# Transformer forward pass with sparse, windowed, gated linear and cross attention

A Trainium2 kernel in raw Bass, and a series of changes to it. Each change is traced through the code, then its result is given.

The kernel runs a stack of attention, MLP, gated-linear, cross-attention and feed-forward stages on one core, with every engine programmed separately and ordered by semaphores. Weights arrive as numbered units in a ring of four slots: the sync engine loads `raw`, the scalar engine makes the high part `wh`, GpSimd makes the low part `wl`, and the tensor engine multiplies and raises `unit_used`. Plain products rotate through PSUM banks 0 to 3, which the vector engine empties and counts in `evac`. Norms pass from `squares` on the scalar engine to `square_sum` on the tensor engine, then through `root`, the vector engine's scaling and `gains`. Each call of `attention` loops over four groups, with scores in banks 0 to 3 and the transposed group output in banks 0 and 1, from which the vector engine fills `ah` and `al`.

## The inputs

The reference program's inputs, by name, type and shape:

~~~text
x: float32 [1, 512, 1024]
c: float32 [1, 1024]
positions: int32 [1, 512]
ada_w: float32 [2, 1024, 6144]
ada_b: float32 [2, 6144]
norm_g: float32 [2, 4, 1024]
nsa_w_in: float32 [1, 1024, 2608]
nsa_w_out: float32 [1, 1024, 1024]
nsa_cmp_pe: float32 [1, 2, 32, 64]
nsa_phi_w1: float32 [1, 2, 2048, 256]
nsa_phi_b1: float32 [1, 2, 256]
nsa_phi_w2: float32 [1, 2, 256, 64]
nsa_phi_b2: float32 [1, 2, 64]
swa_w_in: float32 [1, 1024, 1280]
swa_w_out: float32 [1, 1024, 1024]
swa_sinks: float32 [1, 16]
mlp_w_up: float32 [2, 1024, 4096]
mlp_w_down: float32 [2, 4096, 1024]
mem_2: float32 [1, 256, 1024]
norm_mix_w_2: float32 [1, 1024]
w_in_2: float32 [1, 1024, 2064]
pool_w_2: float32 [1, 4, 128, 128]
pool_scale_2: float32 [1, 512]
gk_w2_2: float32 [1, 16, 256]
gk_b_2: float32 [1, 256]
gla_norm_w_2: float32 [1, 128]
w_out_2: float32 [1, 1024, 1024]
norm_xattn_w_2: float32 [1, 1024]
norm_mem_w_2: float32 [1, 1024]
xattn_wq_2: float32 [1, 1024, 1024]
xattn_wkv_2: float32 [1, 1024, 2048]
xattn_wo_2: float32 [1, 1024, 1024]
norm_ffn_w_2: float32 [1, 1024]
ffn_w_up_2: float32 [1, 1024, 5632]
ffn_conv_w_2: float32 [1, 3, 5632]
ffn_conv_b_2: float32 [1, 5632]
ffn_w_down_2: float32 [1, 2816, 1024]
norm_final_w_2: float32 [1024]
~~~

## The kernel

This version passes the check below. Parts that the changes do not touch are left out, as marked.

~~~python
from contextlib import ExitStack
import concourse.bass as bass
import numpy as np
from concourse import mybir
F32 = mybir.dt.float32
F32R = mybir.dt.float32r
I32 = mybir.dt.int32
ALU = mybir.AluOpType
ACT = mybir.ActivationFunctionType
X = mybir.AxisListType.X
P = 128
D = 1024
S = 512
DC = D // P
SC = S // P
HD = 64
HEADS = D // HD
GROUPS = 4
NCMP = (S - 32) // 16 + 1
MEM = 256
MC = MEM // P
KB = 1024
NEG = -1.0e30
RING = 4
UNITS_NSA_IN = 21
UNITS_PHI = 8
UNITS_OUT = 8
UNITS_MLP = 64
UNITS_SWA_IN = 11
UNITS_MIX_IN = 17
UNITS_KV = 16
UNITS_Q = 8
FF_CHUNKS = 22
FF_GROUPS = (8, 8, 6)
UNITS_FFN = 2 * FF_CHUNKS + 8 * len(FF_GROUPS)
STAGES = (("nsa_in", UNITS_NSA_IN), ("phi", UNITS_PHI), ("nsa_out", UNITS_OUT), ("mlp0", UNITS_MLP),
# ... lines 37 to 39 left out
FIRST = {}
# ... lines 41 to 44 left out
UNITS = _n
SMALL = (("ones", P), ("ident", P), ("diag", P), ("prev", P), ("cmp_add", SC * P),
# ... lines 47 to 51 left out
COL = {}
# ... lines 53 to 56 left out
SMALL_COLS = _n
class Count:
    def __init__(self, sem, start=0):
        self.sem, self.base, self.turn, self.per, self.inner = sem, start, None, 0, 0
    def add(self, n=1):
        self.inner += n
        return self.now()
    def now(self, ahead=0):
        if self.turn is None:
            return self.base + self.inner + ahead
        return self.turn * self.per + (self.base + self.inner + ahead)
    def enter(self, turn, per):
        self.base += self.inner
        self.turn, self.per, self.inner = turn, per, 0
    def leave(self, turns):
        assert self.inner == self.per, f"{self.sem}: {self.inner} in a turn, not {self.per}"
        self.base += self.per * turns
        self.turn, self.inner = None, 0
# ... lines 75 to 85 left out
def build(nc, src, out):
    ctx = ExitStack()
    sb0 = (nc.sbuf_base + 63) // 64 * 64
    def at(name, kib, shape, dt=F32):
        return nc.alloc_sbuf_tensor_at(name, shape, dt, offset=sb0 + int(kib * KB))
    def sem(name):
        return ctx.enter_context(nc.semaphore(name))
    def scratch(name, shape):
        return nc.dram_tensor(name, shape, F32, kind="Internal").ap()
    ps = ctx.enter_context(nc.psum_tensor("ps", [P, 8, S], F32))
# ... lines 96 to 118 left out
    def small(name):
        a, b = COL[name]
        return sm[:, a:b]
# ... lines 122 to 170 left out
    gl2 = at("gl2", w0 + 30, [P, 2, S])
    qd = at("qd", w0 + 34, [P, 2, S])
    kd = at("kd", w0 + 38, [P, 2, S])
    ke = at("ke", w0 + 42, [P, 2, S])
    ken = at("ken", w0 + 46, [P, SC, 2 * P])
    stt = at("stt", w0 + 50, [P, 8, 2, P])
    sct = at("sct", w0 + 58, [P, 2, 4, 2, HD])
    dec = at("dec", w0 + 62, [P, 2, 8])
    pd = at("pd", w0 + 62.5, [P, S])
    pe2 = at("pe2", w0 + 64.5, [P, S])
    me = at("me", w0, [P, DC, MEM])
    mh = at("mh", w0 + 8, [P, DC, MEM], F32R)
    ml = at("ml", w0 + 16, [P, DC, MEM], F32R)
    xk = at("xk", w0 + 24, [P, DC, MEM])
    xv = at("xv", w0 + 32, [P, MC, D])
    xq = at("xq", w0 + 40, [P, DC, S])
    xp = at("xp", w0 + 56, [P, 2, MEM])
    xt = at("xt", w0 + 58, [P, 2, MC, S])
    xs = at("xs", w0 + 66, [P, 16, 4])
# ... lines 190 to 202 left out
    ada_used = sem("ada_used")
    ada_sum = sem("ada_sum")
    ada_read = sem("ada_read")
    setup_done = sem("setup_done")
    ang_done = sem("ang_done")
    trig_made = sem("trig_made")
    trig_kept = sem("trig_kept")
    trig_in = sem("trig_in")
    x_new = sem("x_new")
    y_new = sem("y_new")
    sq_made = sem("sq_made")
    sq_used = sem("sq_used")
    std_made = sem("std_made")
    t_made = sem("t_made")
    high_made = sem("high_made")
    a_ready = sem("a_ready")
    rot_made = sem("rot_made")
    rot_kept = [sem(f"rot_kept{i}") for i in range(2)]
    kc_made = sem("kc_made")
    v_made = sem("v_made")
    v_kept = [sem(f"v_kept{i}") for i in range(2)]
    c_kept = sem("c_kept")
    x2_in = [sem(f"x2_in{i}") for i in range(2)]
# ... lines 226 to 280 left out
    TAU = 2 * float(np.pi)
# ... lines 282 to 284 left out
    ROUND = 1.5 * 2 ** 23
    PI_IN = float(np.nextafter(np.float32(np.pi), np.float32(0)))
    V_STEPS = {"nsa": 127, "swa": 51}
    ROT_DMAS, ROT_DMAS_SWA, V_DMAS = (16, 16), (16, 8), (4, 4)
    def kv_place(n, pair):
        return (2, 3, 6, 7)[2 * (n % 2) + n // 4], n // 2 % 2 * 256 + pair * P
    A_READY = {k: DC * i for i, k in enumerate(("nsa_in", "mlp0", "swa_in", "mlp1", "mix_in", "xq", "mem", "ffn"))}
    BANKS_MIX_OUT = FIRST["xq"] - 4 + 4
    FFN_BLOCKS = (("up", 0), ("up", 1), ("down", 0), ("up", 2), ("down", 1), ("down", 2))
    SCALE = HD ** -0.5
    def works(ncmp, branches):
        return [("cmp", 0, i) for i in range(ncmp)] + [(b, j, i) for b in branches for j in range(4) for i in range(SC)]
    NSA = dict(works=works(SC, (0, 1)), window=False, base=0, turns=0, sink=False)
    SWA = dict(works=works(0, (0,)), window=True, base=GROUPS * len(NSA["works"]), turns=GROUPS, sink=True)
    def keys_of(att, i):
        return (max(i - 1, 0) if att["window"] else 0), i + 1
    MLP_BLOCKS = (("up", 0), ("up", 1), ("down", 0), ("up", 2), ("down", 1), ("up", 3), ("down", 2), ("down", 3))
    block = ctx.enter_context(nc.Block())
    @block.sync
    def _(sp):
# ... lines 305 to 307 left out
        def units(a, b):
            def one(u, slot):
                if not isinstance(u, int) or u >= RING:
                    sp.wait_ge(lo_done, u - (RING - 1))
                sp.dma_start(raw[:, slot].rearrange("p k m -> p (k m)"),
                             src["units"][bass.ds(u, 1)].rearrange("a p n -> p (a n)")).then_inc(raw_in[slot], 16)
            over_units(sp, a, b, one)
        def group_loads(att, g, first):
            n, ncmp = len(att["works"]), len(att["works"]) % 16
            def after(work):
                if not first:
                    sp.wait_ge(pv_made, g * n + (att["base"] + work - n))
                elif att["base"]:
                    sp.wait_ge(pv_made, att["base"])
# ... lines 322 to 355 left out
        for r in range(2):
            sp.wait_ge(rot_kept[r], 16 * ROT_DMAS[r])
            sp.wait_ge(v_kept[r], 16 * V_DMAS[r])
        sp.wait_ge(vb_clear, 1)
        group_loads(NSA, 0, True)
# ... lines 361 to 366 left out
        for r in range(2):
            sp.wait_ge(rot_kept[r], 16 * (ROT_DMAS[r] + ROT_DMAS_SWA[r]))
        sp.wait_ge(v_kept[0], 16 * (V_DMAS[0] + GROUPS))
        group_loads(SWA, 0, True)
        with sp.Fori(1, GROUPS) as g:
# ... lines 372 to 380 left out
    def _(pool):
        def low(u, slot):
            pool.wait_ge(hi_done, u + 1)
            nc.gpsimd.tensor_tensor(wl[:, slot], raw[:, slot], wh[:, slot].bitcast(F32), ALU.subtract).then_inc(lo_done, 1)
        over_units(pool, 0, UNITS, low)
    @block.tensor
    def _(pe):
        done = [0]
        def bank_free(n):
            if not isinstance(n, int) or n >= RING:
                pe.wait_ge(evac, n - (RING - 1))
# ... lines 392 to 399 left out
        def products_t(bank, slot, high, low, tokens, ready=None):
# ... lines 401 to 409 left out
            return mm
        def gemm(first, count, high, low, turned=False, tokens=S, ks=DC, ready=None, each=1):
            n0 = done[0] - first
            def one(u, slot):
                n = u + n0
                bank = (slot + n0) % RING
                bank_free(n)
                pe.wait_ge(lo_done, u + 1)
                if turned:
                    mm = products_t(bank, slot, high, low, tokens, ready)
                else:
                    mm = products(ps[:, bank, 0:tokens], slot, high, low, ks=ks, ready=ready)
                mm.then_inc(unit_used, 1)
            over_units(pe, first, first + count, one)
            done[0] += count
# ... lines 425 to 432 left out
        def square_sums(tokens=S):
            for c in range(DC):
                square_sum(c, tokens)
        def gemm_squared(first, high, low, ready=None, ks=DC):
            for c in range(DC):
                gemm(first + c, 1, high, low, ready=ready, ks=ks)
                if c:
                    square_sum(c - 1)
            square_sum(DC - 1)
        def ada(part):
            pe.wait_ge(ada_used, 8 * (part + 1))
            for m in range(8):
                mm = nc.tensor.matmul(ps[:, 6 + part % 2, m:m + 1], acc[:, m * P:(m + 1) * P], small("ones")[:, 0:1],
                                      start=True, stop=True)
            mm.then_inc(ada_sum, 1)
        def attention(att):
            works, base, n = att["works"], att["base"], len(att["works"])
            ncmp = n % 16
            pe.wait_ge(evac, done[0])
            def group(g):
                w0 = g * n + base
                def score(w):
                    kind, j, i = works[w]
                    t = slice(i * P, (i + 1) * P)
                    bank = w % 4
                    if w >= 4:
                        pe.wait_ge(p_made, w0 + (w - 3))
                    elif w < 2:
                        pe.wait_ge(o_split, 2 * (g + att["turns"]))
                    if kind == "cmp":
                        if w == 0:
                            pe.wait_ge(kcs_in, (g + 1) * 16)
                            for h in range(4):
                                pe.wait_ge(q_in[h], (g + (att["turns"] + 1)) * 16)
                        for h in range(4):
                            for part in range(2):
                                mm = nc.tensor.matmul(ps[:, bank, 32 * h:32 * h + 32], qs[:, h, t], kcs[:, part],
                                                      start=part == 0, stop=part == 1)
                    else:
                        if i == 0 and j == 0:
                            pe.wait_ge(k_in[kind], (g + (att["turns"] + 1)) * 16)
                        if i == 0 and w < 16 and not ncmp:
                            pe.wait_ge(q_in[j], (g + (att["turns"] + 1)) * 16)
                        a, b = keys_of(att, i)
                        width = (b - a) * P
# ... lines 478 to 499 left out
                def value(w):
# ... lines 501 to 508 left out
                    else:
                        if i == 0 and j == 0:
                            pe.wait_ge(vv_in[kind], (g + (att["turns"] + 1)) * 16)
                        a, b = keys_of(att, i)
                        for m in range(b - a):
# ... lines 514 to 521 left out
                    turn(w)
                    if w:
                        value(w - 1)
                value(n - 1)
                pe.wait_ge(o_added, w0 + n)
                for f in range(2):
                    for i in range(SC):
                        mm = nc.tensor.transpose(ps[:, f, i * P:(i + 1) * P], og[:, i, f * P:(f + 1) * P], small("ident"))
                    mm.then_inc(o_turned, 1)
            with pe.Fori(0, GROUPS) as g:
                group(g)
        def mlp(name, hid0, layer):
            u = FIRST[name]
            for b, (what, grp) in enumerate(MLP_BLOCKS):
                if what == "up":
                    gemm(u, 8, ah, al, ready=(a_ready, A_READY[name]))
                else:
                    pe.wait_ge(hid_made, hid0 + 8 * (grp + 1))
                    if b == 7:
                        gemm_squared(u, hh[:, grp % 2], hl[:, grp % 2])
                    else:
                        gemm(u, 8, hh[:, grp % 2], hl[:, grp % 2])
                if layer == 0 and b < 6:
                    ada(6 + b)
                u += 8
# ... lines 547 to 554 left out
        for m in range(4):
            n = done[0]
            bank_free(n)
            for half in range(2):
# ... lines 559 to 562 left out
                products(ps[:, n % RING, 0:4 * NCMP], v % RING, xb_h, xb_l, k0=8 * half,
                         first=half == 0, last=half == 1).then_inc(unit_used, 1)
            done[0] += 1
        w2 = small("w2").rearrange("p (k c d) -> p k c d", k=2, c=2)
        pe.wait_ge(h1_made, 4)
        for c in range(2):
            mm = nc.tensor.matmul(ps[0:HD, 4, 0:4 * NCMP], w2[:, 0, c], h1[:, 0, c], start=c == 0, stop=c == 1)
        for g in range(GROUPS):
            for c in range(2):
                mm = nc.tensor.matmul(ps[0:NCMP, 5, g * HD:(g + 1) * HD], h1[:, 1, c, g * NCMP:(g + 1) * NCMP],
                                      w2[:, 1, c], start=c == 0, stop=c == 1)
        mm.then_inc(comp_made, 1)
        pe.wait_ge(comp_ready, 1)
        attention(NSA)
        pe.wait_ge(o_split, 8)
        gemm_squared(FIRST["nsa_out"], ah, al)
        square_sums()
        mlp("mlp0", 0, 0)
        square_sums()
        gemm(FIRST["swa_in"], 10, ah, al, ready=(a_ready, A_READY["swa_in"]))
        gemm(FIRST["swa_in"] + 10, 1, ah, al, turned=True)
        attention(SWA)
        pe.wait_ge(o_split, 16)
        gemm_squared(FIRST["swa_out"], ah, al)
        square_sums()
        mlp("mlp1", 32, 1)
        square_sums()
        gemm(FIRST["mix_in"], 13, ah, al, ready=(a_ready, A_READY["mix_in"]))
        gemm(FIRST["mix_in"] + 13, 4, ah, al, turned=True)
        pe.wait_ge(evac, done[0] - 16)
        for c in range(2):
            mm = nc.tensor.matmul(ps[:, 6 + c], small("gk_w2")[0:16, c * P:(c + 1) * P], lo_g[:], start=True, stop=True)
# ... lines 595 to 677 left out
        for what, grp in FFN_BLOCKS:
# ... lines 679 to 682 left out
            else:
                pe.wait_ge(hid_made, 64 + sum(FF_GROUPS[:grp + 1]))
                if grp == 2:
                    gemm_squared(u, hh[:, grp % 2], hl[:, grp % 2], ks=n)
# ... lines 687 to 690 left out
    def _(dve):
# ... lines 692 to 698 left out
        def mark(ins):
            ins.then_inc(v_step, 1)
            return chain.add()
        def link(ins):
            dve.wait_ge(v_step, mark(ins))
        def rms(slot, tokens=S):
            stds[0] += 1
            dve.wait_ge(std_made, stds[0])
            link(v.reciprocal(rs[:, slot, 0:tokens], rs[:, slot, 0:tokens]))
# ... lines 708 to 724 left out
            def scaled(c):
                v.tensor_tensor(tt[:, c % 3, 0:tokens], src_t[:, c], rs[:, 1, 0:tokens], ALU.mult).then_inc(t_made, 1)
# ... lines 727 to 736 left out
        def bank():
            b = banks[0] % RING
            banks[0] += 1
            units[0] += 1
            dve.wait_ge(unit_used, units[0])
            return ps[:, b]
        def banks_loop(count, one, steps=0):
            with dve.Fori(0, count // RING) as it:
                chain.enter(it, steps)
                for j in range(RING):
                    dve.wait_ge(unit_used, it * RING + (units[0] + j + 1))
                    one(it * RING + j, j, ps[:, (banks[0] + j) % RING])
                chain.leave(count // RING)
            banks[0] += count
            units[0] += count
# ... lines 752 to 760 left out
        for half in range(2):
# ... lines 762 to 767 left out
            link(v.tensor_scalar(ang[:, 3], ang[:, 3], half * TAU / 4, PI_IN, ALU.add, ALU.min))
            v.tensor_scalar(ang[:, 5 - half], ang[:, 3], -PI_IN, None, ALU.max).then_inc(ang_done, 1)
        def ada_read_out(part):
            dve.wait_ge(ada_sum, part + 1)
            link(v.tensor_tensor(mod[:, 8 * part:8 * part + 8], ps[:, 6 + part % 2, 0:8],
                                 small("ada_b")[:, 8 * part:8 * part + 8], ALU.add))
        def ada_coef(layer):
            def m(p):
                return mod[:, 48 * layer + 8 * p:48 * layer + 8 * p + 8]
            def g(i):
                return small("norm_g")[:, 32 * layer + 8 * i:32 * layer + 8 * i + 8]
# ... lines 779 to 799 left out
        def rotary(dmas, whole=False):
# ... lines 801 to 808 left out
            v.tensor_tensor(pair[:, 2], b, cos, ALU.mult).then_inc(evac, 1)
            dve.wait_ge(evac, banks[0])
            if whole:
                v.tensor_tensor(rot_f[:, 0], pair[:, 0], pair[:, 1], ALU.subtract)
                v.tensor_tensor(rot_f[:, 1], pair[:, 2], pair[:, 3], ALU.add).then_inc(kc_made, 1)
                return
            v.tensor_tensor(pair[:, 4], pair[:, 0], pair[:, 1], ALU.subtract)
            link(v.tensor_tensor(pair[:, 5], pair[:, 2], pair[:, 3], ALU.add))
            r = rots[0] % 2
            dve.wait_ge(rot_kept[r], 16 * rot_uses[r])
            rot_uses[r] += dmas
            rots[0] += 1
            link(v.tensor_copy(rot_h[:, r], pair[:, 4:6]))
            v.tensor_tensor(rot_l[:, r], pair[:, 4:6], rot_h[:, r].bitcast(F32), ALU.subtract).then_inc(rot_made, 1)
        v_uses = [0, 0]
        def keep_value(n, dmas):
            dve.wait_ge(v_kept[n % 2], 16 * v_uses[n % 2])
            v_uses[n % 2] += dmas
            v.tensor_copy(vtmp[:, n % 2], bank()).then_inc(evac, 1)
        def token_blocks(kind):
            dve.wait_ge(x2_in[kind], 32)
            if kind:
                dve.wait_ge(unit_used, FIRST["phi"] + 4)
            for j in range(16):
                op = v.tensor_scalar(xb[:, j].rearrange("p (g n) -> p g n", g=4),
                                     x2[:, kind, :, 2 * j:2 * j + 16 * NCMP - 15:16],
                                     small("pe")[:, 16 * kind + j:16 * kind + j + 1], None, ALU.add)
            link(op)
            link(v.tensor_copy(xb_h[:], xb[:]))
            v.tensor_tensor(xb_l[:], xb[:], xb_h[:].bitcast(F32), ALU.subtract).then_inc(xb_made, 1)
        def attention(att):
            works, base, n = att["works"], att["base"], len(att["works"])
            ncmp = n % 16
            with dve.Fori(0, GROUPS) as g:
# ... lines 843 to 917 left out
                for f in range(2):
                    dve.wait_ge(o_turned, 2 * g + (2 * att["turns"] + f + 1))
                    link(v.tensor_copy(ah[:, bass.ds(2 * g + f, 1)], ps[:, f:f + 1]))
                    v.tensor_tensor(al[:, bass.ds(2 * g + f, 1)], ps[:, f:f + 1], ah[:, bass.ds(2 * g + f, 1)].bitcast(F32),
                                    ALU.subtract).then_inc(o_split, 1)
                chain.leave(GROUPS)
        def copy_out(count=8):
            for c in range(count):
                v.tensor_copy(y[:, c], bank()).then_inc(evac, 1)
        def mlp(layer):
            for b, (what, grp) in enumerate(MLP_BLOCKS):
                ada_now = layer == 0 and b < 6
                if ada_now:
                    part = 6 + b
                    link(v.memset(acc[:], 0.0))
                def ada_step(i, j):
                    if ada_now:
                        n = i + 8 * part
                        turn = (i - j) * 8 + (64 * (part - 6) + 16 * (j // 2) + 16 + 12 * 16)
                        dve.wait_ge(ada_in[j % 2], turn)
                        v.scalar_tensor_tensor(out=acc[:], in0=ada_ring[:, j % 2], scalar=cond[:, bass.ds(i, 1)], in1=acc[:],
                                               op0=ALU.mult, op1=ALU.add).then_inc(ada_used, 1)
                        dve.wait_ge(ada_used, n + 1)
                def up(i, j, bk):
                    r, r2 = rs[:, 0], rs[:, 1]
                    v.tensor_scalar(r, bk, 0.0, None, ALU.max).then_inc(evac, 1)
                    dve.wait_ge(evac, i + (banks[0] + 1))
                    link(v.tensor_tensor(r2, r, r, ALU.mult))
                    link(v.tensor_copy(hh[:, grp % 2, bass.ds(i, 1)], rs[:, 1:2]))
                    v.tensor_tensor(hl[:, grp % 2, bass.ds(i, 1)], rs[:, 1:2], hh[:, grp % 2, bass.ds(i, 1)].bitcast(F32),
                                    ALU.subtract).then_inc(hid_made, 1)
                    ada_step(i, j)
                def down(i, j, bk):
                    b4 = (banks[0] + j) % RING
                    yc = y[:, bass.ds(i, 1)]
                    if grp == 0:
                        v.tensor_copy(yc, ps[:, b4:b4 + 1]).then_inc(evac, 1)
                    else:
                        v.tensor_tensor(yc, ps[:, b4:b4 + 1], yc, ALU.add).then_inc(evac, 1)
                    ada_step(i, j)
                banks_loop(8, up if what == "up" else down, steps=8 if what == "up" else 0)
                if ada_now:
                    ada_read_out(part)
            if layer == 0:
                ada_coef(1)
# ... lines 963 to 978 left out
        for m in range(4):
            n = banks[0]
            banks[0] += 1
            units[0] += 2
            dve.wait_ge(unit_used, units[0])
            v.tensor_scalar(h1[:, m // 2, m % 2], ps[:, n % RING, 0:4 * NCMP], small("b1")[:, m:m + 1], None,
                            ALU.add).then_inc(evac, 1)
# ... lines 986 to 998 left out
        for r in range(2):
            dve.wait_ge(rot_kept[r], 16 * ROT_DMAS[r])
            dve.wait_ge(v_kept[r], 16 * V_DMAS[r])
        dve.wait_ge(comp_kept, 16 * 5)
        v.memset(vb[:], 0.0).then_inc(vb_clear, 1)
# ... lines 1004 to 1015 left out
        for r in range(2):
            dve.wait_ge(rot_kept[r], 16 * (ROT_DMAS[r] + ROT_DMAS_SWA[r]))
        dve.wait_ge(v_kept[0], 16 * (V_DMAS[0] + GROUPS))
        attention(SWA)
        copy_out()
# ... lines 1021 to 1025 left out
        def out_bank(o, rows=P, cols=S, scale=None):
            b = bank()[0:rows, 0:cols]
            (v.tensor_copy(o, b) if scale is None else v.tensor_scalar(o, b, scale, None, ALU.mult)).then_inc(evac, 1)
        out_bank(lo_g[:], rows=16)
        for c in range(2):
# ... lines 1031 to 1041 left out
        for c in range(2):
            link(v.tensor_scalar(qd[:, c], ps[:, 6 + c], small("gk_b")[:, c:c + 1], None, ALU.add))
            v.scalar_tensor_tensor(out=gl2[:, c], in0=qd[:, c], scalar=-1.0, in1=qd[:, c], op0=ALU.mult,
                                   op1=ALU.min).then_inc(gate_exp, 1)
            v.tensor_scalar(gl[:, c], qd[:, c], 0.0, None, ALU.min)
        for g in range(4):
# ... lines 1048 to 1080 left out
        dve.wait_ge(cum_exp, 1)
        v.tensor_tensor(qd[:], qd[:], mq[:], ALU.mult)
        v.tensor_tensor(kd[:], kd[:], mk[:], ALU.mult)
        v.tensor_tensor(ke[:], ke[:], mk[:], ALU.mult).then_inc(decays, 1)
        dve.wait_ge(ke_turned, 1)
        for c in range(2):
            op = v.tensor_copy(ken[:, :, c * P:(c + 1) * P], ps[:, 4 + c].rearrange("p (i d) -> p i d", i=SC))
        op.then_inc(ken_made, 1)
        dve.wait_ge(gla_scores, 1)
        for h in range(4):
            for n2 in range(4):
                col = n2 * P + h // 2 * HD
                v.tensor_tensor(sct[:, h % 2, n2, h // 2], ps[:, h % 2, col:col + HD], small("tri"), ALU.mult)
        link(v.memset(stt[:, 0], 0.0))
        dve.wait_ge(chunk_kv, 1)
        for n in range(7):
            for c in range(2):
                b, col = kv_place(n, c)
                op = v.scalar_tensor_tensor(out=stt[:, n + 1, c], in0=stt[:, n, c], scalar=dec[:, c, n:n + 1],
                                            in1=ps[:, b, col:col + P], op0=ALU.mult, op1=ALU.add)
            if n < 6:
                link(op)
            else:
                op.then_inc(states, 1)
        for h in range(4):
# ... lines 1106 to 1109 left out
                inner = ps[:, 2 * odd + h // 2, h % 2 * 256:h % 2 * 256 + 256].rearrange("p (n t) -> p n t", t=64)
                op = v.tensor_tensor(o, inner, o, ALU.add)
            op.then_inc(gla_o, 1)
        for h in range(4):
            dve.wait_ge(gla_std, h + 1)
            link(v.reciprocal(rs[:, h % 2], rs[:, h % 2]))
            op = v.tensor_tensor(tt[:, 0], go[:, h], rs[:, h % 2], ALU.mult)
            op.then_inc(gla_used, 1)
            dve.wait_ge(gla_used, h + 1)
            link(v.scalar_tensor_tensor(out=tt[:, 1], in0=tt[:, 0], scalar=small("gla_norm"), in1=mr[:, h],
                                        op0=ALU.mult, op1=ALU.mult))
            link(v.tensor_copy(ah[:, 4 + h], tt[:, 1]))
            v.tensor_tensor(al[:, 4 + h], tt[:, 1], ah[:, 4 + h].bitcast(F32), ALU.subtract).then_inc(mix_ready, 1)
        def add_out():
            for c in range(DC):
                v.tensor_tensor(x[:, c], bank(), x[:, c], ALU.add).then_inc(evac, 1)
        add_out()
        norm(x, ah, al)
        for c in range(DC):
            out_bank(xq[:, c])
        norm(me, mh, ml, MEM)
        for c in range(DC):
# ... lines 1132 to 1135 left out
        def xmax(w):
            dve.wait_ge(xs_made, w + 1)
            link(v.tensor_reduce(xs[:, w, 0:1], ps[:, w % 4, 0:MEM], X, ALU.max))
            v.tensor_scalar(xs[:, w, 1:2], xs[:, w, 0:1], -(256 ** -0.5), None, ALU.mult).then_inc(xn_made, 1)
        def xsplit(h):
            for e in range(2):
                dve.wait_ge(xo_made, 2 * h + e + 1)
                link(v.tensor_copy(ah[:, 2 * h + e], ps[:, 6 + e]))
                v.tensor_tensor(al[:, 2 * h + e], ps[:, 6 + e], ah[:, 2 * h + e].bitcast(F32),
                                ALU.subtract).then_inc(xo_split, 1)
# ... lines 1146 to 1166 left out
        for what, grp in FFN_BLOCKS:
            if what == "up":
                n = FF_GROUPS[grp]
                turns = n // 2
                with dve.Fori(0, turns) as it:
                    chain.enter(it, 12)
                    for j in range(RING):
                        dve.wait_ge(unit_used, it * RING + (units[0] + j + 1))
                        c = it * 2 + (c0 + j // 2)
                        o = uc[:, j // 2, j % 2]
# ... lines 1177 to 1191 left out
                def down(i, j, bk):
                    b4 = (banks[0] + j) % RING
                    xc = x[:, bass.ds(i, 1)]
                    v.tensor_tensor(xc, ps[:, b4:b4 + 1], xc, ALU.add).then_inc(evac, 1)
# ... lines 1196 to 1207 left out
    def _(act):
# ... lines 1209 to 1214 left out
        def link(ins):
            ins.then_inc(a_step, 1)
            act.wait_ge(a_step, chain.add())
        def highs(first, last):
            def high(u, slot):
                act.wait_ge(raw_in[slot], (u // RING + 1) * 16 if isinstance(u, int) else (u - slot) * 4 + 16)
                if not isinstance(u, int) or u >= RING:
                    act.wait_ge(unit_used, u - (RING - 1))
                a.copy(wh[:, slot], raw[:, slot]).then_inc(hi_done, 1)
            over_units(act, first, min(last, UNITS), high)
        def squares(chunk, wait, tokens=S, count=DC):
            for c in range(count):
                act.wait_ge(wait[0], wait[1](c) if callable(wait[1]) else wait[1] + c + 1)
                if squared[0] >= 2:
                    act.wait_ge(sq_used, squared[0] - 1)
                a.activation(sq[:, squared[0] % 2, 0:tokens], chunk[:, c], ACT.Square).then_inc(sq_made, 1)
                squared[0] += 1
        def highs_and_squares(u, out_t, bank0):
            for c in range(DC):
                highs(u + RING + c, u + RING + c + 1)
                squares(out_t[:, c:c + 1], (evac, lambda _: bank0 + c + 1), count=1)
        def root(slot, tokens=S):
            act.wait_ge(sq_used, squared[0])
            a.activation(rs[:, slot, 0:tokens], ps[:, 4 + stds[0] % 2, 0:tokens], ACT.Sqrt, bias=eps[:],
                         scale=1.0 / D).then_inc(std_made, 1)
            stds[0] += 1
        def gains(high, gain, shift=None, tokens=S):
            for c in range(DC):
                act.wait_ge(t_made, DC * normed[0] + c + 1)
                t = tt[:, c % 3, 0:tokens]
                link(a.activation(t, t, ACT.Identity, bias=0.0 if shift is None else shift(c), scale=gain(c)))
                a.copy(high[:, c], t).then_inc(high_made, 1)
            normed[0] += 1
        def coef_at(layer, which):
            return lambda c: coef[:, layer, which, c:c + 1]
        def small_at(name):
            return lambda c: small(name)[:, c:c + 1]
        act.wait_ge(setup_done, 1)
# ... lines 1253 to 1260 left out
        gains(ah, coef_at(0, 0), coef_at(0, 1))
        def store_rot(index, att, grp):
            r = index % 2
            act.wait_ge(rot_made, index + 1)
            for low_part, rot in enumerate((rot_h, rot_l)):
                for half in range(2):
                    src_ap = rot[:, r, half].bitcast(F32)
                    if grp is not None:
                        row = 64 * low_part + 32 * half
                        act.dma_start(qscr[4 * grp:4 * grp + 4, row:row + 32], src_ap).then_inc(rot_kept[r], 16)
                        continue
                    for twice in range(2):
                        row = 64 * twice + 32 * half
                        act.dma_start(kscr[att, :, low_part, row:row + 32], src_ap).then_inc(rot_kept[r], 16)
        def store_value(n, bank, places):
            act.wait_ge(evac, bank + 1)
            for e, (branch, group) in enumerate(places):
                half = e % 2 if len(places) == 2 else e // 2
                act.dma_start(vscr[branch, group], vtmp[:, n % 2].rearrange("p (i f) -> p i f", i=SC)[
                    :, :, HD * half:HD * half + HD]).then_inc(v_kept[n % 2], 16)
        u = FIRST["nsa_in"]
        highs(4, 6)
# ... lines 1283 to 1308 left out
        def attention(att):
            works, base, n = att["works"], att["base"], len(att["works"])
            with act.Fori(0, GROUPS) as g:
                chain.enter(g, 0)
                w0 = g * n + base
                def exponential(w):
                    kind, j, i = works[w]
                    s = w % 4
                    act.wait_ge(nm_made, w0 + (w + 1))
                    if kind == "cmp":
                        o = pr[:, w % 2, 0:P]
                        a.activation(o, o, ACT.Exp, scale=SCALE).then_inc(p_made, 1)
                        return
                    if w >= 2:
                        act.wait_ge(p_turned, w0 + (w - 1))
                    c0, c1 = keys_of(att, i)
                    if att["sink"]:
                        a.activation(st[:, 4, s:s + 1], gs[:, 0, j:j + 1], ACT.Exp, bias=st[:, 2, s:s + 1])
                    a.activation(pr[:, w % 2, 0:(c1 - c0) * P], ps[:, s, 0:(c1 - c0) * P], ACT.Exp, bias=st[:, 2, s:s + 1],
                                 scale=SCALE, accum_out=st[:, 1, s:s + 1]).then_inc(p_made, 1)
                def copy(w):
                    kind, j, i = works[w]
                    act.wait_ge(p_turned, w0 + (w + 1))
                    if w >= 2:
                        act.wait_ge(pv_made, w0 + (w - 1))
                    c0, c1 = keys_of(att, i)
                    cols = P if kind == "cmp" else (c1 - c0) * P
                    a.copy(pt[:, w % 2, 0:cols], ps[:, 4 + w % 2, 0:cols]).then_inc(pt_made, 1)
                exponential(0)
                for w in range(n):
                    if w + 1 < n:
                        exponential(w + 1)
                    copy(w)
                chain.leave(GROUPS)
        def copied(first_bank):
            return (evac, first_bank)
        def mlp(name, layer, b0):
            u = FIRST[name]
            if layer:
                highs(u + RING, u + UNITS_MLP - DC + RING)
                highs_and_squares(u + UNITS_MLP - DC, y, b0 + UNITS_MLP - DC)
                return
            def load(n, slot):
                act.wait_ge(ada_used, n - 1)
                act.dma_start(ada_ring[:, slot], src["ada"][bass.ds(n, 1)].rearrange("a p n -> p (a n)")).then_inc(ada_in[slot], 16)
            act.wait_ge(unit_used, u + 1)
            load(48, 0)
            for part in range(6):
                for it in range(2):
                    for j in range(RING):
                        i = part * 8 + it * RING + j
                        highs(u + RING + i, u + RING + i + 1)
                        if i + 1 < 48:
                            load(48 + i + 1, (i + 1) % 2)
            highs(u + RING + 48, u + UNITS_MLP - DC + RING)
            highs_and_squares(u + UNITS_MLP - DC, y, b0 + UNITS_MLP - DC)
        attention(NSA)
        u = FIRST["nsa_out"]
        n = 25
        highs_and_squares(u, y, n)
        n += 8
        root(0)
        squares(x, (x_new, 0))
        root(1)
        gains(ah, coef_at(0, 3), coef_at(0, 4))
        mlp("mlp0", 0, n)
        n += 64
        root(0)
        squares(x, (x_new, DC))
        root(1)
        gains(ah, coef_at(1, 0), coef_at(1, 1))
        u = FIRST["swa_in"]
        for p in range(5):
            highs(u + RING + 2 * p, u + RING + 2 * p + 2)
            store_rot(6 + p, 0, p if p < 4 else None)
        highs(u + RING + 10, u + RING + 11)
        store_value(0, n + 10, [(0, g) for g in range(GROUPS)])
        n += UNITS_SWA_IN
        attention(SWA)
        u = FIRST["swa_out"]
        highs_and_squares(u, y, n)
        n += 8
        root(0)
        squares(x, (x_new, 2 * DC))
        root(1)
        gains(ah, coef_at(1, 3), coef_at(1, 4))
        mlp("mlp1", 1, n)
        n += 64
        root(0)
        squares(x, (x_new, 3 * DC))
        root(1)
        gains(ah, small_at("norm_mix"))
        highs(FIRST["mix_in"] + RING, FIRST["mix_in"] + 13 + RING)
        act.wait_ge(evac, n + 9)
        a.activation(mr[:], mr[:], ACT.Silu).then_inc(silu_made, 4)
        highs(FIRST["mix_in"] + 13 + RING, FIRST["mix_out"] + RING)
        n += UNITS_MIX_IN + 4
        act.wait_ge(gate_exp, 2)
# ... lines 1407 to 1418 left out
        def head_square(h):
            act.wait_ge(gla_o, h + 1)
            if h >= 2:
                act.wait_ge(gla_ss, h - 1)
            a.activation(sq[:, h % 2], go[:, h], ACT.Square).then_inc(gla_sq, 1)
        def head_root(h):
            act.wait_ge(gla_ss, h + 1)
            if h >= 2:
                act.wait_ge(gla_used, h - 1)
            a.activation(rs[:, h % 2], ps[:, 4 + h % 2], ACT.Sqrt, bias=eps[:], scale=1.0 / P).then_inc(gla_std, 1)
        head_square(0)
        for h in range(4):
            if h < 3:
                head_square(h + 1)
            head_root(h)
        highs_and_squares(FIRST["mix_out"], x, n)
        n += 8
        root(1)
        gains(ah, small_at("norm_xattn"))
        highs(FIRST["xq"] + RING, FIRST["kv"] + RING)
        squares(me, (x_in, lambda c: 32), tokens=MEM)
        root(1, MEM)
        gains(mh, small_at("norm_mem"), tokens=MEM)
        highs(FIRST["kv"] + RING, FIRST["xo"] + RING)
        n += UNITS_Q + UNITS_KV
        def xexp(w):
            act.wait_ge(xn_made, w + 1)
            if w >= 2:
                act.wait_ge(xp_turned, w - 1)
            a.activation(xp[:, w % 2], ps[:, w % 4, 0:MEM], ACT.Exp, bias=xs[:, w, 1:2], scale=256 ** -0.5,
                         accum_out=xs[:, w, 2:3]).then_inc(xp_made, 1)
        xexp(0)
        for w in range(16):
            if w + 1 < 16:
                xexp(w + 1)
            h, i = w // SC, w % SC
            act.wait_ge(xp_turned, w + 1)
            if i == 0 and h >= 2:
                act.wait_ge(xo_made, 2 * (h - 1))
            a.copy(xt[:, h % 2, :, i * P:(i + 1) * P],
                   ps[:, 4 + w % 2, 0:MEM].rearrange("p (m q) -> p m q", m=MC)).then_inc(xt_made, 1)
        highs_and_squares(FIRST["xo"], x, n)
        n += UNITS_OUT
        root(1)
        gains(ah, small_at("norm_ffn"))
        u = FIRST["ffn"]
        c0 = 0
        for what, grp in FFN_BLOCKS:
            if what == "down":
                if grp == 2:
                    highs_and_squares(u, x, n)
                else:
                    highs(u + RING, u + 8 + RING)
                u += 8
                n += 8
                continue
            size = FF_GROUPS[grp]
            for c in range(size):
                highs(u + RING + 2 * c, u + RING + 2 * c + 2)
                act.wait_ge(evac, n + 2 * c + 1)
                o = uc[:, c % 2, 0]
                a.activation(o, o, ACT.Silu).then_inc(conv_silu, 1)
            u += 2 * size
            n += 2 * size
        root(1)
    ctx.close()
def unit_tiles(w, order=None):
    rows, cols = w.shape
    w = np.pad(w, ((0, -rows % D), (0, -cols % P)))
    t = w.reshape(w.shape[0] // D, DC, P, w.shape[1] // P, P).transpose(3, 0, 2, 1, 4)
    return t.reshape(t.shape[0], t.shape[1], P, D)
def halves(w, heads):
    t = w.reshape(w.shape[0], heads // 4, 4, 2, 32).transpose(0, 1, 3, 2, 4)
    return t.reshape(w.shape[0], heads * HD)
def flat(t):
    return t.reshape(-1, P, D)
def mlp_units(up, down):
    a, b = unit_tiles(up), unit_tiles(down)
    parts = []
    for what, g in (("u", 0), ("u", 1), ("d", 0), ("u", 2), ("d", 1), ("u", 3), ("d", 2), ("d", 3)):
        parts.append(flat(a[8 * g:8 * g + 8] if what == "u" else b[:, g:g + 1]))
    return parts
def by_chunk(v):
    return np.ascontiguousarray(np.asarray(v).reshape(-1, P).T)
def lay_out(i):
# ... lines 1504 to 1507 left out
    for kind in range(2):
        units.append(flat(unit_tiles(i["nsa_phi_w1"][0, kind])))
    units.append(flat(unit_tiles(i["nsa_w_out"][0])))
    units += mlp_units(i["mlp_w_up"][0], i["mlp_w_down"][0])
    q, k, v = np.split(i["swa_w_in"][0], [1024, 1152], axis=1)
    k4 = np.repeat(k.reshape(D, 2, HD), 2, axis=1).reshape(D, 4 * HD)
    units.append(flat(unit_tiles(np.concatenate([halves(q, HEADS), halves(k4, 4), v], axis=1))))
    units.append(flat(unit_tiles(i["swa_w_out"][0])))
    units += mlp_units(i["mlp_w_up"][1], i["mlp_w_down"][1])
    p, q, k, v, g, r = np.split(i["w_in_2"][0], [512, 768, 1024, 1536, 1552], axis=1)
    g = np.pad(g, ((0, 0), (0, P - g.shape[1])))
    units.append(flat(unit_tiles(np.concatenate([g, q, k, r, p, v], axis=1))))
    units.append(flat(unit_tiles(i["w_out_2"][0])))
    units.append(flat(unit_tiles(i["xattn_wq_2"][0])))
    units.append(flat(unit_tiles(i["xattn_wkv_2"][0])))
    units.append(flat(unit_tiles(i["xattn_wo_2"][0])))
    up = unit_tiles(i["ffn_w_up_2"][0]).reshape(2, FF_CHUNKS, P, D).transpose(1, 0, 2, 3)
    down = i["ffn_w_down_2"][0]
    for what, n in (("u", 0), ("u", 1), ("d", 0), ("u", 2), ("d", 1), ("d", 2)):
        a, b = sum(FF_GROUPS[:n]), sum(FF_GROUPS[:n + 1])
        units.append(flat(up[a:b]) if what == "u" else flat(unit_tiles(down[a * P:b * P])))
    units = np.concatenate(units)
    assert units.shape[0] == UNITS, units.shape
    f = np.float32
# ... lines 1532 to 1534 left out
    cmp_add = np.tile(cmp_add.reshape(SC, P, 1, 32), (1, 1, 4, 1)).transpose(1, 0, 2, 3).reshape(P, SC * P)
# ... lines 1536 to 1538 left out
    parts = dict(
        ones=np.ones((P, P)), ident=np.eye(P), diag=np.where(k_ <= q_, 0.0, NEG), prev=np.where(k_ > q_, 0.0, NEG),
        cmp_add=cmp_add, inv=np.tile(inv, 4)[:, None], cT=by_chunk(i["c"][0]),
# ... lines 1542 to 1561 left out
def kernel(**inputs):
# ... lines 1563 to 1567 left out
    for name, a in laid.items():
        a = np.ascontiguousarray(a)
        arrays[f"in_{name}"] = a
        src[name] = nc.dram_tensor(f"in_{name}", a.shape, mybir.dt.from_np(a.dtype), kind="ExternalInput").ap()
    out = nc.dram_tensor("out_0", (P, DC, S), F32, kind="ExternalOutput").ap()
# ... lines 1573 to 1577 left out
~~~

## The check

Each version is built for the chip and then run in the instruction-level simulator with its race detector on. The run must end, and the outputs must be finite and agree with the reference within bounds. A version can fail by a data race (a PSUM bank conflict among them), a semaphore race, a deadlock, NaN or inf, wrong values, a read of memory that it has not written, or a refusal by the build. The simulator fills memory that was never written with NaN and refuses most reads of bytes that still belong to an earlier tile.

## Change 1, to the kernel above

~~~diff
--- before.py
+++ after.py
@@ -457,8 +457,6 @@
                     bank = w % 4
                     if w >= 4:
                         pe.wait_ge(p_made, w0 + (w - 3))
-                    elif w < 2:
-                        pe.wait_ge(o_split, 2 * (g + att["turns"]))
                     if kind == "cmp":
                         if w == 0:
                             pe.wait_ge(kcs_in, (g + 1) * 16)
~~~

The change removes the wait on `o_split` that the tensor engine makes in `score` before the first two works of each group in `attention`. Two things are to be checked: whether the vector engine's copies of `ps[:, 0]` and `ps[:, 1]` into `ah` and `al` finish before the next group's scores overwrite those banks, and whether the waits left in `score` order these accesses in both attentions.

A group ends with the tensor engine transposing `og` into `ps[:, 0]` and `ps[:, 1]`, raising `o_turned` after each. For each `f` the vector engine waits for `o_turned`, copies `ps[:, f:f + 1]` into `ah`, waits in `link`, then reads the same bank again for `al`. Only that second read raises `o_split`. In the next group `bank = w % 4` sends works 0 and 1 to banks 0 and 1.

In `score`, `p_made` is awaited only for `w >= 4`. Work 0 of the first attention is "cmp" and waits for `kcs_in` and four `q_in`; the second attention's work 0 waits for `k_in` and `q_in`. All of these count loads into SBUF, which the printed `after` paces by `pv_made`, not by `o_split`.

So in the first attention's group 1 the compressed-key product can write bank 0 while the vector engine still reads bank 0 for `al`. The PSUM page of the Trainium skill says that two engines on one bank and quadrant collide and that the hardware does not arbitrate.

Verdict: it fails with a data race.

Result: the version failed with a data race.

~~~text
PsumBankConflict: PSUM bank conflict (core 0): PE WRITE(ps) and the earlier DVE READ(ps) both use PSUM bank 0, partitions 0-31, and nothing orders them: the earlier instruction is DVE instruction #439 and engine PE is only synchronized with DVE instructions through #437. Two engines may not access one 2048-byte PSUM bank within the same 32-partition quadrant at the same time, reads included and whether or not their bytes overlap (here partitions 0-127 on DVE and 0-127 on PE): the bank is one single-ported RAM per partition and the hardware does not arbitrate. On trn2 the NEFF runs to completion and NRT reports TRAINIUM_NC_ERROR_TYPE_PSUM_COLLISION (NRT_EXEC_COMPLETED_WITH_ERR, code 1004), a colliding read can return corrupted data and a colliding Activation or DVE write is mostly dropped; measured for every pairing of a PE write, an Activation read or write and a DVE read or write in one block, clean across quadrants and across banks. Order the two with a semaphore wait, or put them on different banks. (neuron-cc's scheduler fences such pairs, in a pass concourse does not run; Tile serializes the accesses to each PSUM bank.)
[cut]
~~~

## Change 2, to the kernel above

~~~diff
--- before.py
+++ after.py
@@ -574,7 +574,6 @@
         mm.then_inc(comp_made, 1)
         pe.wait_ge(comp_ready, 1)
         attention(NSA)
-        pe.wait_ge(o_split, 8)
         gemm_squared(FIRST["nsa_out"], ah, al)
         square_sums()
         mlp("mlp0", 0, 0)
@@ -582,7 +581,6 @@
         gemm(FIRST["swa_in"], 10, ah, al, ready=(a_ready, A_READY["swa_in"]))
         gemm(FIRST["swa_in"] + 10, 1, ah, al, turned=True)
         attention(SWA)
-        pe.wait_ge(o_split, 16)
         gemm_squared(FIRST["swa_out"], ah, al)
         square_sums()
         mlp("mlp1", 32, 1)
~~~

The change removes the tensor engine's waits for `o_split` to reach 8 and 16, which stood between each `attention` call and the `gemm_squared` after it. Two things are to be checked: whether the last group's chunks of `ah` and `al` are written before `gemm_squared` reads them, and whether banks 0 and 1 of `ps` are read out before its products overwrite them.

Group `g` of the first attention writes chunks `2 * g + f` of `ah` and `al`, so group 3 writes 6 and 7 and brings `o_split` to 8. The tensor engine's only other printed wait on it, `2 * (g + att["turns"])` in `score`, asks for 6 at `g` = 3. `gemm_squared(FIRST["nsa_out"], ah, al)` passes no `ready`, so nothing orders chunks 6 and 7 before its reads.

That stage starts at unit 21 + 8 = 29, slot 1, with `done[0]` at 25. Then `n0` is -4 and the bank is (1 - 4) % 4 = 1. `bank_free` asks `evac` for 22, while `attention` already waited for 25. The `highs` after the attention begin at `u + RING`, so unit 29 is already split.

The tensor engine therefore raises `o_turned` to 8 and starts unit 29 in bank 1. The vector engine, done with `f` = 0, then reads bank 1 for chunk 7 of `ah`, beside those writes. The unit's first matmul already writes bank 1, so this conflict needs no read of chunks 6 and 7. The second attention has the same gap, 14 against 16.

Verdict: it fails with a data race.

Result: the version failed with a data race.

~~~text
PsumBankConflict: PSUM bank conflict (core 0): DVE READ(ps) and the earlier PE WRITE(ps) both use PSUM bank 1, partitions 0-31, and nothing orders them: the earlier instruction is PE instruction #2346 and engine DVE is only synchronized with PE instructions through #2338. Two engines may not access one 2048-byte PSUM bank within the same 32-partition quadrant at the same time, reads included and whether or not their bytes overlap (here partitions 0-127 on PE and 0-127 on DVE): the bank is one single-ported RAM per partition and the hardware does not arbitrate. On trn2 the NEFF runs to completion and NRT reports TRAINIUM_NC_ERROR_TYPE_PSUM_COLLISION (NRT_EXEC_COMPLETED_WITH_ERR, code 1004), a colliding read can return corrupted data and a colliding Activation or DVE write is mostly dropped; measured for every pairing of a PE write, an Activation read or write and a DVE read or write in one block, clean across quadrants and across banks. Order the two with a semaphore wait, or put them on different banks. (neuron-cc's scheduler fences such pairs, in a pass concourse does not run; Tile serializes the accesses to each PSUM bank.)
[cut]
~~~

## Change 3, to the kernel above

~~~diff
--- before.py
+++ after.py
@@ -1373,6 +1373,7 @@
         gains(ah, coef_at(0, 3), coef_at(0, 4))
         mlp("mlp0", 0, n)
         n += 64
+        squares(y, (evac, n - 8))
         root(0)
         squares(x, (x_new, DC))
         root(1)
@@ -1386,7 +1387,9 @@
         n += UNITS_SWA_IN
         attention(SWA)
         u = FIRST["swa_out"]
-        highs_and_squares(u, y, n)
+        for c in range(DC):
+            highs(u + RING + c, u + RING + c + 1)
+            squares(y[:, c:c + 1], (evac, lambda _, c=c: n + c + 1), count=1)
         n += 8
         root(0)
         squares(x, (x_new, 2 * DC))
@@ -1394,6 +1397,7 @@
         gains(ah, coef_at(1, 3), coef_at(1, 4))
         mlp("mlp1", 1, n)
         n += 64
+        squares(y, (evac, n - 8))
         root(0)
         squares(x, (x_new, 3 * DC))
         root(1)
@@ -1431,16 +1435,18 @@
             if h < 3:
                 head_square(h + 1)
             head_root(h)
-        highs_and_squares(FIRST["mix_out"], x, n)
+        highs(FIRST["mix_out"] + RING, FIRST["kv"] + RING)
         n += 8
-        root(1)
-        gains(ah, small_at("norm_xattn"))
-        highs(FIRST["xq"] + RING, FIRST["kv"] + RING)
         squares(me, (x_in, lambda c: 32), tokens=MEM)
         root(1, MEM)
         gains(mh, small_at("norm_mem"), tokens=MEM)
-        highs(FIRST["kv"] + RING, FIRST["xo"] + RING)
-        n += UNITS_Q + UNITS_KV
+        highs(FIRST["kv"] + RING, FIRST["xq"] + RING)
+        squares(x, (evac, lambda c: n))
+        root(1)
+        n += UNITS_KV
+        gains(ah, small_at("norm_xattn"))
+        highs(FIRST["xq"] + RING, FIRST["xo"] + RING)
+        n += UNITS_Q
         def xexp(w):
             act.wait_ge(xn_made, w + 1)
             if w >= 2:
@@ -1457,7 +1463,8 @@
                 act.wait_ge(xo_made, 2 * (h - 1))
             a.copy(xt[:, h % 2, :, i * P:(i + 1) * P],
                    ps[:, 4 + w % 2, 0:MEM].rearrange("p (m q) -> p m q", m=MC)).then_inc(xt_made, 1)
-        highs_and_squares(FIRST["xo"], x, n)
+        highs(FIRST["xo"] + RING, FIRST["ffn"] + RING)
+        squares(x, (evac, n))
         n += UNITS_OUT
         root(1)
         gains(ah, small_at("norm_ffn"))
@@ -1465,10 +1472,7 @@
         c0 = 0
         for what, grp in FFN_BLOCKS:
             if what == "down":
-                if grp == 2:
-                    highs_and_squares(u, x, n)
-                else:
-                    highs(u + RING, u + 8 + RING)
+                highs(u + RING, u + 8 + RING)
                 u += 8
                 n += 8
                 continue
@@ -1480,6 +1484,7 @@
                 a.activation(o, o, ACT.Silu).then_inc(conv_silu, 1)
             u += 2 * size
             n += 2 * size
+        squares(x, (evac, n - 8))
         root(1)
     ctx.close()
 def unit_tiles(w, order=None):
@@ -1518,8 +1523,8 @@
     g = np.pad(g, ((0, 0), (0, P - g.shape[1])))
     units.append(flat(unit_tiles(np.concatenate([g, q, k, r, p, v], axis=1))))
     units.append(flat(unit_tiles(i["w_out_2"][0])))
+    units.append(flat(unit_tiles(i["xattn_wkv_2"][0])))
     units.append(flat(unit_tiles(i["xattn_wq_2"][0])))
-    units.append(flat(unit_tiles(i["xattn_wkv_2"][0])))
     units.append(flat(unit_tiles(i["xattn_wo_2"][0])))
     up = unit_tiles(i["ffn_w_up_2"][0]).reshape(2, FF_CHUNKS, P, D).transpose(1, 0, 2, 3)
     down = i["ffn_w_down_2"][0]
~~~

The change rearranges the scalar engine's `highs`, `squares`, `root` and `gains` calls from the first MLP onward and puts the `xattn_wkv_2` units before `xattn_wq_2` in `lay_out`. Two things are to be checked: whether `squares` supplies `sq_made` in the count and at the points that `gemm_squared` and `square_sums` need, and whether the new unit order matches `FIRST`, the gemms and the vector engine's norms.

For `mlp0` the scalar engine's `mlp` still ends in `highs_and_squares`, which makes eight squares of `y`. The new `squares(y, (evac, n - 8))` makes eight more, and `squares(x, (x_new, DC))` is to make another eight: 24 in all. The tensor engine takes eight in `gemm_squared` at `b == 7` and eight in the `square_sums()` after `mlp("mlp0", 0, 0)`: 16.

The extra squares of `y` thus feed the sums meant for `x`, and `root(0)` passes. `squares` waits for `sq_used` to reach `squared[0] - 1`, so two squares of `x` are made and the third blocks. The tensor engine has gone on to `swa_in`, whose `ready` asks `a_ready` for the next norm's chunks. That norm stands in `rms` at the next `std_made`, which `root(1)` gives only after all eight squares of `x`. The circle is closed.

At the second place, `FIRST` keeps `xq` before `kv`, so the swapped units feed the wrong gemms and `highs(FIRST["kv"] + RING, FIRST["xq"] + RING)` gets an end below its start. Those stages lie later and are never reached.

Verdict: it deadlocks.

Result: the version deadlocked.

~~~text
DeadlockException: Deadlock detected!
simulate(): machine quiescent with 54 timeline(s) still parked — deadlock:
  core 0 I-13126: parked on SemWait { wait: SyncWait { sync_type: semaphore, id: 129, ant_name: Some("std_made"), wait_mode: sem_ge_imm, wait_value: Some(5), wait_reg: None }, receive_overhead_ns: 7 }
  core 0 I-13128: parked on DeviceAcquire { device: Engine { engine: DVE, component: WAIT_STAGE }, role: OTHER, parts: DeviceParts { mask: 65535, mode: 0 } }
  core 0 I-13129: parked on DeviceAcquire { device: Engine { engine: DVE, component: WAIT_STAGE }, role: OTHER, parts: DeviceParts { mask: 65535, mode: 0 } }
  core 0 I-13130: parked on DeviceAcquire { device: Engine { engine: DVE, component: WAIT_STAGE }, role: OTHER, parts: DeviceParts { mask: 65535, mode: 0 } }
[cut]
~~~

## Change 4, to the kernel above

~~~diff
--- before.py
+++ after.py
@@ -177,7 +177,6 @@
     sct = at("sct", w0 + 58, [P, 2, 4, 2, HD])
     dec = at("dec", w0 + 62, [P, 2, 8])
     pd = at("pd", w0 + 62.5, [P, S])
-    pe2 = at("pe2", w0 + 64.5, [P, S])
     me = at("me", w0, [P, DC, MEM])
     mh = at("mh", w0 + 8, [P, DC, MEM], F32R)
     ml = at("ml", w0 + 16, [P, DC, MEM], F32R)
@@ -209,7 +208,6 @@
     trig_kept = sem("trig_kept")
     trig_in = sem("trig_in")
     x_new = sem("x_new")
-    y_new = sem("y_new")
     sq_made = sem("sq_made")
     sq_used = sem("sq_used")
     std_made = sem("std_made")
@@ -457,8 +455,6 @@
                     bank = w % 4
                     if w >= 4:
                         pe.wait_ge(p_made, w0 + (w - 3))
-                    elif w < 2:
-                        pe.wait_ge(o_split, 2 * (g + att["turns"]))
                     if kind == "cmp":
                         if w == 0:
                             pe.wait_ge(kcs_in, (g + 1) * 16)
@@ -528,6 +524,7 @@
                     for i in range(SC):
                         mm = nc.tensor.transpose(ps[:, f, i * P:(i + 1) * P], og[:, i, f * P:(f + 1) * P], small("ident"))
                     mm.then_inc(o_turned, 1)
+                pe.wait_ge(o_split, 2 * g + 2 * (att["turns"] + 1))
             with pe.Fori(0, GROUPS) as g:
                 group(g)
         def mlp(name, hid0, layer):
@@ -574,7 +571,6 @@
         mm.then_inc(comp_made, 1)
         pe.wait_ge(comp_ready, 1)
         attention(NSA)
-        pe.wait_ge(o_split, 8)
         gemm_squared(FIRST["nsa_out"], ah, al)
         square_sums()
         mlp("mlp0", 0, 0)
@@ -582,7 +578,6 @@
         gemm(FIRST["swa_in"], 10, ah, al, ready=(a_ready, A_READY["swa_in"]))
         gemm(FIRST["swa_in"] + 10, 1, ah, al, turned=True)
         attention(SWA)
-        pe.wait_ge(o_split, 16)
         gemm_squared(FIRST["swa_out"], ah, al)
         square_sums()
         mlp("mlp1", 32, 1)
@@ -815,14 +810,16 @@
             v.tensor_tensor(pair[:, 4], pair[:, 0], pair[:, 1], ALU.subtract)
             link(v.tensor_tensor(pair[:, 5], pair[:, 2], pair[:, 3], ALU.add))
             r = rots[0] % 2
-            dve.wait_ge(rot_kept[r], 16 * rot_uses[r])
+            if rot_uses[r]:
+                dve.wait_ge(rot_kept[r], 16 * rot_uses[r])
             rot_uses[r] += dmas
             rots[0] += 1
             link(v.tensor_copy(rot_h[:, r], pair[:, 4:6]))
             v.tensor_tensor(rot_l[:, r], pair[:, 4:6], rot_h[:, r].bitcast(F32), ALU.subtract).then_inc(rot_made, 1)
         v_uses = [0, 0]
         def keep_value(n, dmas):
-            dve.wait_ge(v_kept[n % 2], 16 * v_uses[n % 2])
+            if v_uses[n % 2]:
+                dve.wait_ge(v_kept[n % 2], 16 * v_uses[n % 2])
             v_uses[n % 2] += dmas
             v.tensor_copy(vtmp[:, n % 2], bank()).then_inc(evac, 1)
         def token_blocks(kind):
@@ -1087,10 +1084,11 @@
             op = v.tensor_copy(ken[:, :, c * P:(c + 1) * P], ps[:, 4 + c].rearrange("p (i d) -> p i d", i=SC))
         op.then_inc(ken_made, 1)
         dve.wait_ge(gla_scores, 1)
-        for h in range(4):
-            for n2 in range(4):
-                col = n2 * P + h // 2 * HD
-                v.tensor_tensor(sct[:, h % 2, n2, h // 2], ps[:, h % 2, col:col + HD], small("tri"), ALU.mult)
+        link(v.tensor_scalar(sct[:].rearrange("p a n b t -> p a (n b t)"), ps[:, 0:2], 3e38, -3e38, ALU.min, ALU.max))
+        for h in range(2):
+            for b in range(2):
+                v.tensor_tensor(sct[:, h, :, b], sct[:, h, :, b],
+                                small("tri")[:, None, :].to_broadcast([P, 4, HD]), ALU.mult)
         link(v.memset(stt[:, 0], 0.0))
         dve.wait_ge(chunk_kv, 1)
         for n in range(7):
@@ -1116,6 +1114,8 @@
             op = v.tensor_tensor(tt[:, 0], go[:, h], rs[:, h % 2], ALU.mult)
             op.then_inc(gla_used, 1)
             dve.wait_ge(gla_used, h + 1)
+            if h == 0:
+                dve.wait_ge(silu_made, 4)
             link(v.scalar_tensor_tensor(out=tt[:, 1], in0=tt[:, 0], scalar=small("gla_norm"), in1=mr[:, h],
                                         op0=ALU.mult, op1=ALU.mult))
             link(v.tensor_copy(ah[:, 4 + h], tt[:, 1]))
@@ -1340,8 +1340,6 @@
                         exponential(w + 1)
                     copy(w)
                 chain.leave(GROUPS)
-        def copied(first_bank):
-            return (evac, first_bank)
         def mlp(name, layer, b0):
             u = FIRST[name]
             if layer:
~~~

The change moves the `o_split` wait to each group's end, drops those after `attention`, clamps scores into `sct` before masking, adjusts some vector-engine waits and deletes unused names. Two things are to be checked: whether the moved wait's count covers every later use of banks 0 and 1, `ah` and `al`, and whether the clamp and `tri` products leave each masked score at its place in `sct`.

Each group raises `o_split` twice, once per `f`, on the `al` subtraction. That is the last read of `ps[:, f:f + 1]` and follows the linked copy into `ah`. The moved wait asks for 2, 4, 6, 8 in the first attention and 10, 12, 14, 16 in the second, the full count after each group. The next group's works 0 and 1 and the `gemm_squared` call after each `attention` therefore find banks 0 and 1 read and `ah` and `al` written. The vector engine needs only `o_turned`, raised ahead of the wait, so the wait ends.

In `sct`, `(n b t)` is column `n * 128 + b * 64 + t`, equal to the removed `col` with `b` as `h // 2`, and `a` is the bank `h % 2`. `link` holds the products until the clamp has finished, a semaphore being one of the remedies that the skill's VectorE page gives for a stale read between dependent instructions. Four products, each over four chunks, cover all sixteen slices.

The Silu that adds 4 to `silu_made` is issued ahead of `head_root(0)`, whose `gla_std` the vector engine has already awaited. The skipped `rot_kept` and `v_kept` waits asked for zero.

Verdict: it passes the check.

Result: the version passed the check.

## Change 5, to the kernel above

~~~diff
--- before.py
+++ after.py
@@ -1431,16 +1431,18 @@
             if h < 3:
                 head_square(h + 1)
             head_root(h)
-        highs_and_squares(FIRST["mix_out"], x, n)
+        highs(FIRST["mix_out"] + RING, FIRST["kv"] + RING)
         n += 8
-        root(1)
-        gains(ah, small_at("norm_xattn"))
-        highs(FIRST["xq"] + RING, FIRST["kv"] + RING)
         squares(me, (x_in, lambda c: 32), tokens=MEM)
         root(1, MEM)
         gains(mh, small_at("norm_mem"), tokens=MEM)
-        highs(FIRST["kv"] + RING, FIRST["xo"] + RING)
-        n += UNITS_Q + UNITS_KV
+        highs(FIRST["kv"] + RING, FIRST["xq"] + RING)
+        squares(x, (evac, lambda c: n))
+        root(1)
+        n += UNITS_KV
+        gains(ah, small_at("norm_xattn"))
+        highs(FIRST["xq"] + RING, FIRST["xo"] + RING)
+        n += UNITS_Q
         def xexp(w):
             act.wait_ge(xn_made, w + 1)
             if w >= 2:
@@ -1457,7 +1459,8 @@
                 act.wait_ge(xo_made, 2 * (h - 1))
             a.copy(xt[:, h % 2, :, i * P:(i + 1) * P],
                    ps[:, 4 + w % 2, 0:MEM].rearrange("p (m q) -> p m q", m=MC)).then_inc(xt_made, 1)
-        highs_and_squares(FIRST["xo"], x, n)
+        highs(FIRST["xo"] + RING, FIRST["ffn"] + RING)
+        squares(x, (evac, n))
         n += UNITS_OUT
         root(1)
         gains(ah, small_at("norm_ffn"))
@@ -1465,10 +1468,7 @@
         c0 = 0
         for what, grp in FFN_BLOCKS:
             if what == "down":
-                if grp == 2:
-                    highs_and_squares(u, x, n)
-                else:
-                    highs(u + RING, u + 8 + RING)
+                highs(u + RING, u + 8 + RING)
                 u += 8
                 n += 8
                 continue
@@ -1480,6 +1480,7 @@
                 a.activation(o, o, ACT.Silu).then_inc(conv_silu, 1)
             u += 2 * size
             n += 2 * size
+        squares(x, (evac, n - 8))
         root(1)
     ctx.close()
 def unit_tiles(w, order=None):
@@ -1518,8 +1519,8 @@
     g = np.pad(g, ((0, 0), (0, P - g.shape[1])))
     units.append(flat(unit_tiles(np.concatenate([g, q, k, r, p, v], axis=1))))
     units.append(flat(unit_tiles(i["w_out_2"][0])))
+    units.append(flat(unit_tiles(i["xattn_wkv_2"][0])))
     units.append(flat(unit_tiles(i["xattn_wq_2"][0])))
-    units.append(flat(unit_tiles(i["xattn_wkv_2"][0])))
     units.append(flat(unit_tiles(i["xattn_wo_2"][0])))
     up = unit_tiles(i["ffn_w_up_2"][0]).reshape(2, FF_CHUNKS, P, D).transpose(1, 0, 2, 3)
     down = i["ffn_w_down_2"][0]
~~~

The change reorders the scalar engine's work from `mix_out` on, placing the memory norm and `kv` before `xq` and `squares` after whole runs of `highs`, and swaps two unit blocks in `lay_out`. Two things are to be checked: whether `highs` can advance on `unit_used` while `gemm_squared` waits for `sq_made`, and whether the new order agrees with `FIRST`, the gemms and the vector engine's norms.

The units that `lay_out` places before `mix_out` number 201, and earlier `highs` calls cover units through 204. The new call runs from 205 to `FIRST["kv"] + RING`, and each `high(u)` waits for `unit_used` of `u - 3`. At every printed `gemm_squared` the scalar engine's partner before the change is `highs_and_squares`, one high and one square per unit, and `mix_out` had that partner. `gemm_squared` calls `square_sum(c - 1)` after the gemm of unit `c`.

The tensor engine uses units 201 and 202, so `unit_used` is 203, and enters `square_sum(0)`, which needs a square of `x`. The scalar engine makes highs 205 and 206 and stops at 207, which asks for 204. Its next `squares` call stands behind the whole run of highs. The vector engine's `add_out` waits for the same 204 at its third bank. No engine can move.

At the second place, the diff leaves `FIRST` with `xq` before `kv`, while `lay_out` now puts the `kv` units first and the vector engine still norms `x` before `me`. That second fault lies behind the stopped `mix_out`.

Verdict: it deadlocks.

Result: the version deadlocked.

~~~text
DeadlockException: Deadlock detected!
simulate(): machine quiescent with 23 timeline(s) still parked — deadlock:
  core 0 I-14694: parked on SemWait { wait: SyncWait { sync_type: semaphore, id: 106, ant_name: Some("unit_used"), wait_mode: sem_ge_imm, wait_value: Some(204), wait_reg: None }, receive_overhead_ns: 7 }
  core 0 I-14696: parked on DeviceAcquire { device: Engine { engine: DVE, component: WAIT_STAGE }, role: OTHER, parts: DeviceParts { mask: 65535, mode: 0 } }
  core 0 I-14698: parked on DeviceAcquire { device: Engine { engine: DVE, component: WAIT_STAGE }, role: OTHER, parts: DeviceParts { mask: 65535, mode: 0 } }
  core 0 I-14700: parked on DeviceAcquire { device: Engine { engine: DVE, component: WAIT_STAGE }, role: OTHER, parts: DeviceParts { mask: 65535, mode: 0 } }
[cut]
~~~

## Change 6, on top of change 4

~~~diff
--- before.py
+++ after.py
@@ -1084,11 +1084,10 @@
             op = v.tensor_copy(ken[:, :, c * P:(c + 1) * P], ps[:, 4 + c].rearrange("p (i d) -> p i d", i=SC))
         op.then_inc(ken_made, 1)
         dve.wait_ge(gla_scores, 1)
-        link(v.tensor_scalar(sct[:].rearrange("p a n b t -> p a (n b t)"), ps[:, 0:2], 3e38, -3e38, ALU.min, ALU.max))
-        for h in range(2):
-            for b in range(2):
-                v.tensor_tensor(sct[:, h, :, b], sct[:, h, :, b],
-                                small("tri")[:, None, :].to_broadcast([P, 4, HD]), ALU.mult)
+        for h in range(4):
+            for n2 in range(4):
+                col = n2 * P + h // 2 * HD
+                v.tensor_tensor(sct[:, h % 2, n2, h // 2], ps[:, h % 2, col:col + HD], small("tri"), ALU.mult)
         link(v.memset(stt[:, 0], 0.0))
         dve.wait_ge(chunk_kv, 1)
         for n in range(7):
~~~

The change replaces the clamp of `ps[:, 0:2]` into `sct` and the four in-place `tri` products with sixteen products that read `ps` directly. Two things are to be checked: whether every score in `ps[:, 0:2]` that `tri` masks is finite, so that its product is zero, and whether the sixteen slices fill `sct` in the layout its readers expect before they are signalled.

A product with `tri` turns a masked score into zero only where the score is finite, since zero times infinity is NaN. The removed `tensor_scalar` altered no value within 3e38 in magnitude. The kernel above holds these sixteen products word for word, behind the same `dve.wait_ge(gla_scores, 1)`, and meets the check's demand for finite outputs. Apart from the clamp, the version it starts from differs in waits on `o_split`, `rot_kept`, `v_kept` and `silu_made` and in unused names, none of which feeds `qd`, `kd` or the decays. The masked scores are therefore finite.

With `h` and `n2` each from 0 to 3, the source is bank `h % 2` at column `n2 * P + h // 2 * HD`. Sixteen slices of 64 cover the two banks' 1024 columns once each. The targets `sct[:, h % 2, n2, h // 2]` are distinct and fill 2 x 4 x 2 blocks.

No product reads another's output, so no `link` is needed between them; the dropped `link` takes one increment and one `chain.add()` together. The next count for another engine, `states`, is raised by a later instruction in the vector engine's strict FIFO queue.

Verdict: it passes the check.

Result: the version passed the check.
